# A change to a kernel

A Trainium2 kernel in raw Bass. Each change is traced through the code before it is run; then its result is given, and at the end why.

## The inputs

From the reference program:

~~~python
D_MODEL = 1024
BATCH = 1
SEQ = 256
DEPTH = 2
DEC_BATCH = 8
DEC_SEQ = 4
PAST_LEN = 2048
PAGE_SIZE = 128
N_MIXERS = 2
N_CONV_LAYERS = (DEPTH + N_MIXERS - 1) // N_MIXERS
N_RET_LAYERS = DEPTH // N_MIXERS
CONV_DIM = D_MODEL
CONV_WIDTH = 3
RET_HEADS = 4
RET_DK = D_MODEL // RET_HEADS
RET_DV = 2 * RET_DK
RET_CHUNK = 128
ROPE_BASE = 10000.0
N_MEM = 256
XA_HEADS = 4
XA_DIM = D_MODEL // XA_HEADS
XA_WIDTH = XA_HEADS * XA_DIM
N_GROUPS = 4
EXPERTS_PER_GROUP = 8
N_EXPERTS = N_GROUPS * EXPERTS_PER_GROUP
TOP_K_IN_GROUP = 2
EXPERT_FF = 256
EPS = 1e-6
CONV_MIX_W = 3 * CONV_DIM
CONV_IN = CONV_MIX_W + XA_WIDTH
CONV_OUT_IN = CONV_DIM + XA_WIDTH
RET_MIX_W = 2 * RET_HEADS * RET_DK + 2 * RET_HEADS * RET_DV
RET_IN = RET_MIX_W + XA_WIDTH
RET_OUT_IN = RET_HEADS * RET_DV + XA_WIDTH
kernel_name = 'hybrid_conv_retention_hmoe_step'
_drawn_inputs = setup_inputs
def setup_inputs(seed: int = 0) -> dict:
    key = jax.random.key(seed)
    ks = jax.random.split(key, 24)
    f32 = jnp.float32
    def nrm(k, shape, scale):
        return jax.random.normal(k, shape, f32) * scale
    return {
        'x_prompt': nrm(ks[0], (BATCH, SEQ, D_MODEL), 1.0),
        'x_sample': nrm(ks[1], (DEC_BATCH, DEC_SEQ, D_MODEL), 1.0),
        'state_conv': nrm(ks[2], (N_CONV_LAYERS, DEC_BATCH, CONV_WIDTH - 1, CONV_DIM), 1.0),
        'state_ret': nrm(ks[3], (N_RET_LAYERS, DEC_BATCH, RET_HEADS, RET_DK, RET_DV), 0.25),
        'cache_mem_k': nrm(ks[4], (DEPTH, DEC_BATCH, N_MEM, XA_HEADS, XA_DIM), 1.0),
        'cache_mem_v': nrm(ks[5], (DEPTH, DEC_BATCH, N_MEM, XA_HEADS, XA_DIM), 1.0),
        'mem_prompt': nrm(ks[6], (BATCH, N_MEM, D_MODEL), 1.0),
        'norm_mix': 1.0 + nrm(ks[7], (DEPTH, D_MODEL), 0.02),
        'norm_ffn': 1.0 + nrm(ks[8], (DEPTH, D_MODEL), 0.02),
        'mem_norm': 1.0 + nrm(ks[9], (DEPTH, D_MODEL), 0.02),
        'w_mem_kv': nrm(ks[10], (DEPTH, D_MODEL, 2 * XA_WIDTH), D_MODEL ** -0.5),
        'conv_w_in': nrm(ks[11], (N_CONV_LAYERS, D_MODEL, CONV_IN), D_MODEL ** -0.5),
        'conv_w': nrm(ks[12], (N_CONV_LAYERS, CONV_WIDTH, CONV_DIM), CONV_WIDTH ** -0.5),
        'conv_w_out': nrm(ks[13], (N_CONV_LAYERS, CONV_OUT_IN, D_MODEL), CONV_OUT_IN ** -0.5),
        'ret_w_in': nrm(ks[14], (N_RET_LAYERS, D_MODEL, RET_IN), D_MODEL ** -0.5),
        'ret_gn': 1.0 + nrm(ks[15], (N_RET_LAYERS, RET_HEADS * RET_DV), 0.02),
        'ret_w_out': nrm(ks[16], (N_RET_LAYERS, RET_OUT_IN, D_MODEL), RET_OUT_IN ** -0.5),
        'moe_w_group': nrm(ks[17], (DEPTH, D_MODEL, N_GROUPS), D_MODEL ** -0.5),
        'moe_w_router': nrm(ks[18], (DEPTH, D_MODEL, N_EXPERTS), D_MODEL ** -0.5),
        'moe_w_gate_up': nrm(ks[19], (DEPTH, N_EXPERTS, D_MODEL, 2 * EXPERT_FF), D_MODEL ** -0.5),
        'moe_w_down': nrm(ks[20], (DEPTH, N_EXPERTS, EXPERT_FF, D_MODEL), EXPERT_FF ** -0.5),
        'final_norm': 1.0 + nrm(ks[21], (D_MODEL,), 0.02),
    }
def setup_inputs(seed=0):
    import zlib
    import numpy as np
    out = dict(_drawn_inputs(seed))
    spreads = {}
    factors = {'mem_norm': 2.768, 'ret_gn': 3.099, 'final_norm': 2.752}
    for name, (base, spread) in spreads.items():
        noise = np.random.default_rng([zlib.crc32(name.encode()), seed]).standard_normal(out[name].shape)
        drawn = base * np.exp(spread * noise) if base else spread * noise
        out[name] = __import__('jax').numpy.asarray(drawn.astype(out[name].dtype))
    for name, factor in factors.items():
        out[name] = (out[name] * factor).astype(out[name].dtype)
    return out
~~~

## The kernel

This version passes the check below. Parts that the changes do not touch are left out, as marked.

~~~python
from contextlib import ExitStack
import numpy as np
import concourse.bass as bass
from concourse import mybir
F32 = mybir.dt.float32
I32 = mybir.dt.int32
U32 = mybir.dt.uint32
ALU = mybir.AluOpType
ACT = mybir.ActivationFunctionType
AX = mybir.AxisListType
P = 128
D = 1024
KD = D // P
TP, NB, NS = 256, 8, 4
TD = NB * NS
T = TP + TD
PAST = 2048
NM = 256
H = 4
DV = 512
FF = 256
NE, NG = 32, 4
EPG = NE // NG
EPS = 1e-6
SLOT = 4096
R = 7
SPILL = 6
CAP = 32
PASSES = -(-T // CAP)
# ... lines 30 to 32 left out
SPILL_DVE = {"began": 1, "selected": 2, "gated": 3, "x_out": 5, "xt_out": 7, "gates_out": 8, "silu": 9, "act": 10,
             "actT_out": 11, "rows_out": 13, "added": 21}
STEP_PE, STEP_DVE = 14, 20
BIG = 3.0e38
# ... lines 37 to 50 stand in the diff
         + [("rin", 12), ("rin", 13)]
# ... lines 52 to 55 left out
AT = {name: n for n, name in enumerate(RING)}
SPILL_AT = {("dn", (l, PACKS - 1, 1)): l for l in range(2)}
# ... lines 58 to 64 stand in the diff
        at += w
    return out, at
def parameter_columns():
    cols = [("mix0", 8), ("mix1", 8), ("ffn0", 8), ("ffn1", 8), ("mem0", 8), ("mem1", 8), ("final", 8),
# ... lines 69 to 76 left out
def build(nc, a):
    with ExitStack() as ctx:
# ... lines 79 to 81 left out
        def S(name):
            if name not in sems:
                sems[name] = ctx.enter_context(nc.semaphore(name))
            return sems[name]
# ... lines 86 to 88 left out
        xT_ = sb("xT", KD * T)
        hT_ = sb("hT", KD * T)
        small = sb("small", 96)
        arena = sb("arena", 20992)
        bank = [ctx.enter_context(nc.psum_tensor(f"bank{i}", [P, 512], F32)) for i in range(8)]
        def C(name, rows=P):
            o, w = CC[name]
            return cst[0:rows, o:o + w]
        def G(name):
            o, w = PC[name]
            return par[:, o:o + w]
        def ar(off, n):
            return arena[:, off:off + n]
        def v3(ap, k):
            return ap.rearrange("p (k t) -> p k t", k=k)
        HM1, KTO, VO, SQO, CATO, PHO, QMO = 0, 2048, 4096, 6144, 8448, 15360, 18688
        xT, hT = v3(xT_[:, :], KD), v3(hT_[:, :], KD)
        hm1 = v3(ar(HM1, KD * NM), KD)
        KT = v3(ar(KTO, 2048), 8)
        V = v3(ar(VO, 2048), 2)
        sq = v3(ar(SQO, KD * T), KD)
# ... lines 110 to 136 left out
        bn6, mv, gv = small[:, 36:48], small[:, 48:52], small[:, 52:56]
        idle = small[0:1, 62:63]
        nrm = ar(PHO + 2752, 576)
        ms, rstd = nrm[:, 0:288], nrm[:, 288:576]
        ro = [PHO]
        def rt(n, dt=F32):
# ... lines 143 to 149 stand in the diff
        gf, ng, ne, gs, es, fr = (rt(3) for _ in range(6))
        pen = v3(rt(12), 3)
        lem = rt(96).rearrange("p (b g e) -> p b g e", b=3, g=NG)
        ef, pe2, idxf = (v3(rt(6), 3) for _ in range(3))
        oh = rt(192).rearrange("p (b k e) -> p b k e", b=3, k=2)
        prod = rt(192).rearrange("p (b k e) -> p b k e", b=3, k=2)
# ... lines 156 to 174 stand in the diff
        def landed(eng, name):
            n = AT[name]
            eng.wait_ge(S(f"landed{n % R}"), 16 * (n // R + 1))
# ... lines 178 to 184 stand in the diff
            return ar(o[kind], half), ar(o[kind] + half, half)
# ... lines 186 to 191 left out
                [bank[b][:, 0:T] for b in (4, 5, 4, 5)]
# ... lines 193 to 200 stand in the diff
                l, i, part = c
                eng.wait_ge(S("gu_sum" if k == "gu" else "y_sum"), (4 if k == "gu" else 2) * (PACKS * l + i) + part + 1)
                return
            sem, v = {"kv0": ("kv_sum", 2 * (c + 1)), "kv1": ("kv_sum", 8 + 2 * (c + 1)),
# ... lines 205 to 211 left out
        def _(sp):
# ... lines 213 to 225 left out
            def spill(L):
                sp.wait_ge(S(f"npass{L}"), 1)
                more = sp.value_load(npass[0:1, L:L + 1], min_val=0, max_val=PASSES - 1)
                with sp.If(more > 0):
                    sp.wait_ge(S("y_added"), KD * PACKS * (L + 1))
                    with sp.Fori(0, more) as p:
                        with sp.Fori(0, PACKS) as i:
                            sp.wait_ge(S(f"spill_dve{L}"), p * (STEP_DVE * PACKS) + i * STEP_DVE + SPILL_DVE["began"])
                            for j in range(SPILL):
                                src = a["gu"][bass.ds(i * 4 + (L * 4 * PACKS + j), 1)] if j < 4 else \
                                    a["dn"][bass.ds(i * 2 + (L * 2 * PACKS + j - 4), 1)]
                                sp.dma_start(slot(j), src.rearrange("a p n -> p (a n)")) \
                                  .then_inc(S(f"spill_landed{L}"), 16)
                    sp.wait_ge(S(f"spilled{L}"), 1)
# ... lines 240 to 256 stand in the diff
            for name in SEQ:
# ... lines 258 to 261 left out
                if n >= R:
                    wait_used(sp, RING[n - R])
# ... lines 264 to 270 left out
        def _(pe):
            def norm_sum(name, n):
                if name in COLLECTED:
                    pe.wait_ge(S("squares_added"), COLLECTED[name] + 1)
                for k in (0, KD - 1) if name in COLLECTED else range(KD):
# ... lines 276 to 282 stand in the diff
                w = v3(landed(pe, (f"kv{i}", c)), KD)
                if c < 2:
                    for o in range(2):
                        f = (2 * mb + o) * P
                        for k in range(KD):
                            if i == 0 and j == 0 and o == 0:
                                pe.wait_ge(S("normed"), k + 1)
                            mm = pe.matmul(bank[KV_BANKS[i][j]][:, o * NM:(o + 1) * NM], w[:, k, f:f + P],
                                           src[:, k, :], start=(k == 0), stop=(k == KD - 1), skip_group_check=True)
                    mm.then_inc(S("kv_sum"), 1)
                    return
                for k in range(KD):
                    mm = pe.matmul(bank[KV_BANKS[i][j]][:, :], src[:, k, mb * P:(mb + 1) * P], w[:, k, :],
                                   start=(k == 0), stop=(k == KD - 1))
                mm.then_inc(S("kv_sum"), 1)
            def attention(i):
                pe.wait_ge(S("qmask_x"), i + 1)
                for c in range(4):
                    k2 = landed(pe, (f"kc{i}", c)).rearrange("p (b h m) -> p b h m", b=2, h=8)
                    for bi in range(2):
                        for dt in range(2):
                            for h in range(H):
                                b = 2 * c + bi
                                mm = pe.matmul(bank[0][32 * h:32 * h + 32, 0:NM],
                                               qm[:, 2 * h + dt, 32 * b:32 * b + 32], k2[:, bi, 2 * h + dt, :],
                                               start=(b == 0 and dt == 0), stop=(b == NB - 1 and dt == 1),
                                               skip_group_check=True)
# ... lines 310 to 348 left out
                for c in range(4):
# ... lines 350 to 352 left out
                    for bi in range(2):
                        for mb in range(2):
                            for h in range(H):
                                b = 2 * c + bi
                                mm = pe.matmul(bank[7][32 * h:32 * h + 32, 0:NM],
# ... lines 358 to 360 left out
                                               skip_group_check=True)
# ... lines 362 to 366 left out
            def project_out(i, kt):
                name, per = (("cout", 2), ("rout", 1))[i]
                for o in range(KD):
# ... lines 370 to 372 left out
                    if o >= 4:
                        pe.wait_ge(S("res_add"), 8 * i + o - 3)
# ... lines 375 to 418 stand in the diff
                        mm = pe.matmul(dst[n][:, :], sel[0:m, b, :], htok[b][0:m, n * 512:(n + 1) * 512],
# ... lines 420 to 460 left out
            def experts(L):
# ... lines 462 to 469 left out
                def combine(i):
# ... lines 471 to 473 left out
                    for o in range(KD):
                        if o == 1:
                            pe.wait_ge(S("actT_out"), PACKS * L + min(i + 2, PACKS))
# ... lines 477 to 483 stand in the diff
                        pe.wait_ge(S(f"npass{L}"), 1)
                        more = pe.value_load(npass[0:1, L:L + 1], min_val=0, max_val=PASSES - 1)
# ... lines 486 to 489 left out
                    for c in range(4):
# ... lines 491 to 502 stand in the diff
                    turn_gates().then_inc(S("gt_turned"), 1)
# ... lines 504 to 571 left out
            for c in range(8):
                project_in("cin", c, hT, conv_drained)
            pe.wait_ge(S("conv_out"), 8)
# ... lines 575 to 586 stand in the diff
                pe.wait_ge(S("kvar_ready"), 2 * h + half + 1)
# ... lines 588 to 606 left out
            def fold_outputs(h):
                pe.wait_ge(S("d_ocr"), h + 1)
                pe.wait_ge(S("r_std"), h + 1)
                pe.matmul(bank[4][32 * h:32 * h + 32, :], C("fold")[:, 0:TD], ocr, start=True, stop=True,
                          skip_group_check=True).then_inc(S("d_fold"), 1)
# ... lines 612 to 686 left out
            def cross_states(h):
                for f in range(2):
                    st = landed(pe, ("st", 2 * h + f)).rearrange("p (j d n) -> p j d n", j=4, d=2)
                    for dt in range(2):
                        for j in range(4):
                            b = 4 * f + j
                            pe.matmul(bank[7][32 * j:32 * j + 32, :], qm[:, 2 * h + dt, 32 * b:32 * b + 32],
                                      st[:, j, dt, :], start=(f == 0 and dt == 0), stop=(j > 0 and f == 1 and dt == 1),
                                      skip_group_check=True)
                pe.wait_ge(S("r_std"), h + 1)
                g = slice(32 * h, 32 * h + 32)
                pe.matmul(bank[7][0:TD, :], STd[g, :], vdec[g, :], start=False, stop=True,
                          skip_group_check=True).then_inc(S("d_cross"), 1)
# ... lines 700 to 729 left out
            project_in("rin", 13, hT, last_drained)
            pe.wait_ge(S("qx_out1"), 5)
            pe.wait_ge(S("d_state"), 64)
# ... lines 733 to 780 stand in the diff
                act.wait_ge(S("d_state"), 16 * h + 8 * (f + 1))
# ... lines 782 to 785 left out
            def attention(i):
                act.wait_ge(S("normed"), NORM_DONE[f"mix{i}"])
                act.activation(idle, C("eps")[0:1, :], ACT.Exp)
                for j in range(9):
# ... lines 790 to 793 left out
                    act.activation(Pm[j % 2], src[:, 0:NM], ACT.Exp, bias=nb_[:, j:j + 1], scale=1.0 / 16,
                                   accum_out=rs[:, j:j + 1]).then_inc(S("exp_done"), 1)
# ... lines 796 to 799 left out
                act.activation(od, bank[7][:, 0:NM], ACT.Copy).then_inc(S("od_out"), 1)
            def turned(i, j):
# ... lines 802 to 804 left out
                    act.wait_ge(S("pv_sum"), 4 * i + h - 1)
# ... lines 806 to 825 stand in the diff
                    act.activation(xg[:, 0:512], bank[0][:, :], ACT.Copy).then_inc(S("xg_out_a"), 1)
                def turned_out(i):
                    act.wait_ge(S("xg_turned"), 2 * PACKS * L + 2 * i + 1)
                    act.activation(xgT[:, 0:4, :], v3(bank[0][:, :], 4), ACT.Copy).then_inc(S("xt_out_a"), 1)
                picked_out(0)
                turned_out(0)
                for i in range(PACKS):
                    if i == PACKS - 1:
                        act.wait_ge(S(f"npass{L}"), 1)
                        more = act.value_load(npass[0:1, L:L + 1], min_val=0, max_val=PASSES - 1)
                    act.wait_ge(S("gu_sum"), 4 * PACKS * L + 4 * i + 4)
# ... lines 837 to 844 stand in the diff
                    act.activation(GT, bank[7][:, 0:T], ACT.Copy).then_inc(S("gt_out"), 1)
# ... lines 846 to 848 left out
                    act.activation(yo[:, 0:512], bank[5][:, :], ACT.Copy).then_inc(S("y_out_a"), 1)
# ... lines 850 to 862 left out
            for c in range(8):
# ... lines 864 to 866 left out
                act.activation(c_sb[c % 2], bank[4 * (c % 2)][:, 0:T], ACT.Copy).then_inc(S("c_out"), 1)
# ... lines 868 to 876 stand in the diff
                c = 3 * h + 1
                for q in range(2):
                    act.wait_ge(S("rin_sum"), 4 * c + q + 1)
                    act.activation(vtok[:, q, :], bank[4 + q][:, :], ACT.Copy).then_inc(S("r_vtok"), 1)
                act.wait_ge(S("rin_sum"), 4 * c + 4)
                act.activation(ocr, bank[6][:, :], ACT.Copy).then_inc(S("r_vpart"), 1)
# ... lines 883 to 915 left out
            for o in range(4):
                act.wait_ge(S("rin_sum"), 4 * 13 + o + 1)
                act.activation(qx[:, 4 + o, :], rin_banks(13)[o], ACT.Copy).then_inc(S("qx_out1"), 1)
                if o == 2:
# ... lines 920 to 926 stand in the diff
        @block.vector
        def _(dve):
            def V_(ins):
                chain(dve, "vector_chain", ins)
            def add_square(name, n, k):
                if k < 1 or k == KD - 1:
                    return
                dve.wait_ge(S("squared"), KD * NORM[name] + k + 1)
                ins = dve.tensor_tensor(sq[:, 0, 0:n], sq[:, 0, 0:n], sq[:, k, 0:n], ALU.add)
                if k < KD - 2:
                    V_(ins)
# ... lines 938 to 944 stand in the diff
                        dve.scalar_tensor_tensor(out=dst[:, k, :], in0=src[:, k, :], scalar=G(gname)[:, k:k + 1],
                                                 in1=rstd[:, 0:n], op0=ALU.mult, op1=ALU.mult) \
                           .then_inc(S("normed"), 1)
            def memory_kv():
                for j in range(4, 8):
                    dve.wait_ge(S("kv_sum"), j + 1)
                    dve.tensor_copy(V[:, j % 2, (j // 2 - 2) * 512:(j // 2 - 1) * 512], bank[j][:, :]) \
                       .then_inc(S("v_out"), 1)
            def attention(i, xo):
# ... lines 954 to 998 left out
# ... lines 999 to 1039 stand in the diff
                V_(dve.tensor_tensor(pe2, e8[:, :, 0:2], es.unsqueeze(2).to_broadcast([P, 3, 2]), ALU.mult))
                V_(dve.tensor_tensor(fr, pe2[:, :, 0], pe2[:, :, 1], ALU.add))
                V_(dve.tensor_tensor(fr, fr, gs, ALU.mult))
                V_(dve.reciprocal(fr, fr))
                V_(dve.tensor_scalar(fr, fr, 0.5, None, ALU.mult))
                V_(dve.tensor_tensor(pe2, pe2, fr.unsqueeze(2).to_broadcast([P, 3, 2]), ALU.mult))
                for k in range(2):
# ... lines 1047 to 1056 stand in the diff
                dve.tensor_copy(npass[0:1, i:i + 1], npf[0:1, :]).then_inc(S(f"npass{i}"), 1)
            def chosen_slots(e):
                return dve.tensor_tensor(onehot, C("slots").unsqueeze(1).unsqueeze(1).to_broadcast([P, 3, PK, CAP]),
# ... lines 1060 to 1070 left out
            def experts(L):
# ... lines 1072 to 1076 left out
                def picked_out(i):
                    dve.wait_ge(S("x_picked"), PACKS * L + i + 1)
                    dve.tensor_copy(xg[:, 512:1024], bank[1][:, :]).then_inc(S("xg_out_d"), 1)
                def turned_out(i):
                    dve.wait_ge(S("xg_turned"), 2 * PACKS * L + 2 * i + 2)
                    dve.tensor_copy(xgT[:, 4:8, :], v3(bank[1][:, :], 4)).then_inc(S("xt_out_d"), 1)
                def add_pack(i):
                    for o in range(KD):
# ... lines 1085 to 1090 stand in the diff
                dve.wait_ge(S("gated"), PACKS * L + 1)
# ... lines 1092 to 1183 left out
            for c in range(8):
# ... lines 1185 to 1208 left out
                dve.tensor_tensor(cat[:, c, :], y, bk[2], ALU.mult).then_inc(S("conv_out"), 1)
            dve.wait_ge(S("conv_out"), 8)
# ... lines 1211 to 1217 stand in the diff
            V_(dve.memset(qm_, 0.0))
            cos, sin = C("cos"), C("sin")
# ... lines 1220 to 1242 left out
            for h in range(H):
# ... lines 1244 to 1269 left out
                for q in range(2):
                    dve.wait_ge(S("r_oturn"), 2 * h + q + 1)
                    dst = cat[:, 4 * h:4 * h + 4, q * P:(q + 1) * P]
# ... lines 1273 to 1280 left out
            for e in range(4):
                dst = cat[:, 0:16, TP:T].rearrange("p (h e) t -> p h e t", e=4)[:, :, e, :]
# ... lines 1283 to 1288 left out
            states_out(H - 1, 3)
# ... lines 1290 to 1296 stand in the diff
        @block.gpsimd
        def _(pool):
            def store_memory():
                pool.wait_ge(S("kt_out"), 4)
                pool.dma_start(a["out_mk"][0], KT).then_inc(S("keys_stored0"), 16)
                pool.wait_ge(S("v_out"), 4)
                pool.dma_start(a["out_mv"][0].rearrange("(m p) n -> p m n", p=P), V).then_inc(S("values_stored0"), 16)
# ... lines 1304 to 1309 stand in the diff
                pool.wait_ge(S("y_added"), KD * PACKS * L + KD * PACKS)
# ... lines 1311 to 1316 left out
            pool.dma_start(a["out_cvp"], cvp).then_inc(S("conv_stored"), 16)
            pool.dma_start(a["out_cvs"], cvs).then_inc(S("conv_stored"), 16)
            pool.wait_ge(S("conv_stored"), 32)
            route(0)
# ... lines 1321 to 1327 stand in the diff
            pool.tensor_tensor(gv[:, 0:1], mv[:, 1:2], C("neghalf")[:, 0:1], ALU.pow).then_inc(S("r_pow"), 1)
            route(1)
            experts(1)
            for q in range(2):
                ks = slice(4 * q, 4 * q + 4)
                pool.wait_ge(S("normed"), NORM_DONE["final"] - 4 + 4 * q)
# ... lines 1334 to 1379 left out
    row, tok = i // TD, i % TD
# ... lines 1381 to 1386 left out
    tok = np.arange(3)[None, :] * P + i[:, None]
# ... lines 1388 to 1403 left out
    o["cout"] = tiles(x["conv_w_out"][0], 16, 2)
# ... lines 1405 to 1434 left out
    mv = r["out_mv"].reshape(2, 1, NM, H, 256)
# ... lines 1436 to 1450 left out
~~~

## The check

Each version is built for the chip and then run in the instruction-level simulator with its race detector on. The run must end, and the outputs must be finite and agree with the reference within bounds. A version can fail by a data race, a semaphore race, a deadlock, NaN or inf, wrong values, a read of memory that it has not written, or a refusal by the build. The simulator fills memory that was never written with NaN and refuses most reads of bytes that still belong to an earlier tile.

## Change 1, to the kernel above

~~~diff
--- before.py
+++ after.py
@@ -37,14 +37,14 @@
 BLK = [(0, 128), (128, 128), (256, 32)]
 LOGG = [float(np.log1p(-np.exp2(-5.0 - h))) for h in range(H)]
 SEQ_A = ([("kv0", c) for c in range(4)] + [("cin", c) for c in range(8)] + [("kc0", c) for c in range(4)]
-         + [("vc0", c) for c in range(4)] + [("cout", c) for c in range(4)] + [("kv1", c) for c in (0, 1)])
-VALUES_IN = {2: 2, 4: 3}
+         + [("vc0", c) for c in range(4)] + [("cout", c) for c in range(4)] + [("kv1", 0)])
+MEMORY_IN = {1: 1, 3: 2, 5: 3}
 def pack_sequence(l):
     out = []
     for i in range(PACKS):
         out += [("gu", (l, i, c)) for c in range(4)]
-        if l == 0 and i in VALUES_IN:
-            out.append(("kv1", VALUES_IN[i]))
+        if l == 0 and i in MEMORY_IN:
+            out.append(("kv1", MEMORY_IN[i]))
         out += [("dn", (l, i, n)) for n in range(2)]
     return out
 SEQ_B = ([x for h in range(H) for x in [("rin", 3 * h + c) for c in range(3)] + [("st", 2 * h + f) for f in range(2)]]
@@ -58,7 +58,7 @@
 def constant_columns():
     cols = [("ident", P), ("ones", P), ("tri", P), ("iota", NE), ("cos", T), ("sin", T),
             ("decay", H * 2 * P), ("dmask", TD), ("inner", H * NS), ("tail", 2 * H), ("kvm", 2 * H), ("fold", P),
-            ("neghalf", 2), ("eps", 1), ("valid", 3), ("thr", PASSES - 1), ("slots", CAP)]
+            ("neghalf", 3), ("eps", 1), ("valid", 3), ("thr", PASSES - 1), ("slots", CAP)]
     at, out = 0, {}
     for n, w in cols:
         out[n] = (at, w)
@@ -143,7 +143,8 @@
             x = ar(ro[0], n)
             ro[0] += n
             return x if dt == F32 else x.bitcast(dt)
-        rl = v3(rt(108), 3)
+        rlx = v3(rt(120), 3)
+        rl = rlx[:, :, 0:NG + NE]
         lgp, gm8, em8, e8 = (v3(rt(24), 3) for _ in range(4))
         gi8, ei8 = (v3(rt(24, U32), 3) for _ in range(2))
         g4 = v3(rt(12), 3)
@@ -156,19 +157,22 @@
         M, Gm = v3(rt(96), 3), v3(rt(96), 3)
         cmx, cgt, npf = rt(1), rt(PASSES - 1), rt(1)
         rk = v3(rt(3 * NE), 3)
-        wr_sb = rt(288)
+        wr_sb, lpart = rt(288), rt(288)
+        ms3, rstd3 = rt(3), rt(3)
         npass = small[:, 60:62].bitcast(I32)
-        ROUTE = 1408
-        assert ro[0] <= PHO + ROUTE and PHO + ROUTE + SLOT <= 20992
-        htok = [ar(CATO + 1024 * i, 1024) for i in range(3)]
-        yo = ar(CATO + 3072, 1024)
+        ROUTE = 1728
+        assert ro[0] <= PHO + ROUTE and PHO + ROUTE + 3072 <= 20992
+        XGO = CATO + 2048 + SLOT
+        htok_ = v3(ar(PHO + ROUTE, 3072), 3)
+        htok = [htok_[:, b, :] for b in range(3)]
+        yo, xg = ar(CATO, 1024), ar(CATO + 1024, 1024)
         onehot = ar(SQO, 3 * P).rearrange("p (b c s) -> p b c s", b=3, c=PK)
         gated = ar(SQO + 384, 3 * P).rearrange("p (b c s) -> p b c s", b=3, c=PK)
         onehot_m, gated_m = v3(ar(SQO, 3 * P), 3), v3(ar(SQO + 384, 3 * P), 3)
         act_, tg = ar(SQO + 768, FF), ar(SQO + 1024, FF)
         actT = v3(ar(SQO + 1280, FF), 2)
         GT = ar(SQO + (KD - 1) * T, T)
-        xgT, xg = v3(ar(CATO + 4096, 1024), KD), ar(CATO + 5120, 1024)
+        xgT = v3(ar(XGO, 1024), KD)
         xgT_x, xg_x = v3(ar(HM1, 1024), KD), ar(HM1 + 1024, 1024)
         def slot(s):
             return ring[:, s * SLOT:(s + 1) * SLOT]
@@ -178,7 +182,7 @@
             return slot(n % R)
         def beside(name):
             half = SLOT // 2
-            o = (PHO + ROUTE, KTO, PHO + ROUTE)
+            o = (CATO + 2048, KTO, CATO + 2048)
             kind = EXTRA[name]
             if kind == 3:
                 return hT_[:, 0:half], ar(HM1, half)
@@ -193,8 +197,9 @@
         counts = {}
         block = ctx.enter_context(nc.Block())
         NORM = {"mem": 0, "mix0": 1, "ffn0": 2, "mix1": 3, "ffn1": 4, "final": 5}
-        COLLECTED = {"mix0": 0, "ffn0": 1, "ffn1": 2}
-        NORM_DONE = {"mem": 16, "mix0": 24, "ffn0": 32, "mix1": 40, "ffn1": 48, "final": 56}
+        COLLECTED = {"mix0": 0}
+        SUMS = {"mem": 0, "mix0": 1, "mix1": 2, "final": 3}
+        NORM_DONE = {"mem": 16, "mix0": 24, "mix1": 32, "final": 40}
         def wait_used(eng, name):
             k, c = name
             if k in ("gu", "dn"):
@@ -240,17 +245,16 @@
             def load_beside(name):
                 l = name[1][0]
                 kind = EXTRA[name]
-                if kind < 2:
+                if kind == 1:
                     sp.wait_ge(S("dec_pv"), 4 * l + 4)
                 if kind == 1:
                     sp.wait_ge(S("keys_stored1"), 16)
                     sp.wait_ge(S("values_stored1"), 16)
                 if kind in (0, 2):
-                    sp.wait_ge(S("conv_stored"), 32)
-                    sp.wait_ge(S("normed"), NORM_DONE[f"ffn{l}"])
+                    sp.wait_ge(S("proj"), KD * (l + 1))
                 if kind == 3:
                     sp.wait_ge(S("ret_stored"), 16 * H)
-                    sp.wait_ge(S("h_turned"), 12)
+                    sp.wait_ge(S("h_turned"), 2 * KD)
                 src, dst = source(name), beside(name)
                 for q in range(2):
                     sp.dma_start(dst[q], src[:, q * (SLOT // 2):(q + 1) * (SLOT // 2)]).then_inc(S(f"beside{kind}"), 16)
@@ -276,7 +280,7 @@
                     pe.wait_ge(S("squared"), KD * NORM[name] + k + 1)
                     mm = pe.matmul(bank[7][:, 0:n], C("ones"), sq[:, k, 0:n], start=(k == 0), stop=(k == KD - 1))
                 mm.then_inc(S("sumsq"), 1)
-            KV_BANKS = ((0, 1, 2, 3, 4, 5, 6, 7), (4, 7, 0, 1, 4, 7, 4, 7))
+            KV_BANKS = ((0, 1, 2, 3, 4, 5, 6, 7), (3, 4, 4, 7, 4, 7, 4, 7))
             def memory_kv(i, j):
                 c, mb = divmod(j, 2)
                 src = (hm0, hm1)[i]
@@ -375,44 +379,70 @@
                     for k in range(kt):
                         mm = pe.matmul(bank[1 + o % 4][:, 0:T], w[:, k, :], cat[:, k, :],
                                        start=(k == 0), stop=(k == kt - 1))
-                    mm.then_inc(S("proj"), 1)
-                norm_sum(f"ffn{i}", T)
+                        if k == kt - 1:
+                            mm.then_inc(S("proj"), 1)
+                        if o and k == kt // 2:
+                            partial_logits(i, o - 1)
+                            turn_scaled(i, o - 1)
+                        if o == KD - 1 and k == 3 * kt // 4:
+                            partial_sums(i)
+                last_sums(i)
+            def partial_logits(i, k):
+                wr = v3(wr_sb, KD)
+                if k == 0:
+                    pe.wait_ge(S("router_in"), 16 * (i + 1))
+                pe.wait_ge(S("scaled"), KD * i + k + 1)
+                pe.matmul(bank[6][0:NG + NE, 0:T], wr[:, k, :], hT[:, k, :], start=(k == 0), stop=(k == KD - 2),
+                          skip_group_check=True).then_inc(S("partial"), 1)
+            def turn_scaled(i, k):
+                if k >= 2:
+                    pe.wait_ge(S("htok_out_a"), KD * i + k - 1)
+                    pe.wait_ge(S("htok_out_d"), KD * i + k - 1)
+                for b, (t0, n) in enumerate(BLK):
+                    mm = pe.transpose(bank[5 + 2 * (k % 2)][0:n, b * P:(b + 1) * P], hT[:, k, t0:t0 + n], C("ident"))
+                mm.then_inc(S("h_turned"), 1)
+            def partial_sums(i):
+                E = NG + NE
+                pe.wait_ge(S("squares_added"), i + 2)
+                for b, (t0, n) in enumerate(BLK):
+                    pe.matmul(bank[0][0:n, 40 * b + E:40 * b + E + 1], sq[:, 0, t0:t0 + n], C("ones")[:, 0:1],
+                              start=True, stop=False, skip_group_check=True)
+                pe.wait_ge(S("partial_out"), i + 1)
+                for b, (t0, n) in enumerate(BLK):
+                    pe.matmul(bank[0][0:n, 40 * b:40 * b + E], lpart[0:E, t0:t0 + n], C("ident", E)[:, 0:E],
+                              start=True, stop=False, skip_group_check=True)
+            def last_sums(i):
+                E, k = NG + NE, KD - 1
+                wr = v3(wr_sb, KD)
+                pe.wait_ge(S("scaled"), KD * i + KD)
+                for b, (t0, n) in enumerate(BLK):
+                    mm = pe.matmul(bank[0][0:n, 40 * b:40 * b + E], hT[:, k, t0:t0 + n], wr[:, k, :],
+                                   start=False, stop=True, skip_group_check=True)
+                mm.then_inc(S("logits"), 1)
+                pe.wait_ge(S("squared"), KD * NORM[f"ffn{i}"] + KD)
+                for b, (t0, n) in enumerate(BLK):
+                    mm = pe.matmul(bank[0][0:n, 40 * b + E:40 * b + E + 1], sq[:, k, t0:t0 + n], C("ones")[:, 0:1],
+                                   start=False, stop=True, skip_group_check=True)
+                mm.then_inc(S("ffn_sums"), 1)
+                turn_scaled(i, k)
             def route(i):
-                pe.wait_ge(S("router_in"), 16 * (i + 1))
-                wr = v3(wr_sb, KD)
-                for b, (t0, n) in enumerate(BLK):
-                    for k in range(KD):
-                        if b == 0:
-                            pe.wait_ge(S("normed"), NORM_DONE[f"ffn{i}"] - KD + k + 1)
-                        mm = pe.matmul(bank[6][0:n, b * 36:b * 36 + 36], hT[:, k, t0:t0 + n], wr[:, k, :],
-                                       start=(k == 0), stop=(k == KD - 1))
-                mm.then_inc(S("logits"), 1)
-                for j in range(6):
-                    b, half = divmod(j, 2)
-                    t0, n = BLK[b]
-                    if j >= 4:
-                        pe.wait_ge(S("htok_out"), 6 * i + j - 3)
-                    for k in range(4):
-                        mm = pe.transpose(bank[j % 4][0:n, k * P:(k + 1) * P], hT[:, 4 * half + k, t0:t0 + n],
-                                          C("ident"))
-                    mm.then_inc(S("h_turned"), 1)
                 if i == 0:
                     memory_kv(1, 0)
+                pe.wait_ge(S("htok_out_a"), KD * (i + 1))
                 pe.wait_ge(S("chosen"), i + 1)
-                for b in range(3):
-                    for bb in range(b + 1):
-                        mm = pe.matmul(bank[5][:, b * NE:(b + 1) * NE], C("tri") if bb == b else C("ones"),
-                                       M[:, bb, :], start=(bb == 0), stop=(bb == b))
-                for bb in range(3):
-                    mm = pe.matmul(bank[5][:, 3 * NE:4 * NE], C("ones"), M[:, bb, :], start=(bb == 0), stop=(bb == 2))
+                pe.matmul(bank[5][:, 0:3 * NE], C("tri"), M, start=True, stop=False, skip_group_check=True)
+                for b in (1, 2):
+                    for bb in range(b):
+                        mm = pe.matmul(bank[5][:, b * NE:(b + 1) * NE], C("ones"), M[:, bb, :], start=False,
+                                       stop=(bb == b - 1), skip_group_check=True)
                 mm.then_inc(S("ranks"), 1)
                 if i == 0:
                     memory_kv(1, 1)
-                pe.wait_ge(S("htok_out"), 6 * (i + 1))
-                if i == 0:
-                    memory_kv(1, 2)
-                    memory_kv(1, 3)
-                    pe.wait_ge(S("kv1_out"), 4)
+            def count_chosen():
+                for bb in range(3):
+                    mm = pe.matmul(bank[5][:, 3 * NE:4 * NE], C("ones"), M[:, bb, :], start=(bb == 0), stop=(bb == 2),
+                                   skip_group_check=True)
+                mm.then_inc(S("counted"), 1)
             def picked(sel, dst):
                 for n in range(2):
                     for b, (t0, m) in enumerate(BLK):
@@ -477,7 +507,9 @@
                         if o >= 3:
                             pe.wait_ge(S("y_added"), KD * PACKS * L + KD * i + o - 2)
                         spread(o).then_inc(S("spread"), 1)
+                pe.wait_ge(S("htok_scaled"), 3 * (L + 1))
                 pick(0)
+                count_chosen()
                 turn_x(0)
                 for i in range(PACKS):
                     if i == PACKS - 1:
@@ -491,12 +523,14 @@
                         gate_up_chunk(c, gate_up_landed(L, i, c), xgT).then_inc(S("gu_sum"), 1)
                     if i + 1 < PACKS:
                         pick(i + 1)
-                    if L == 0 and i in VALUES_IN:
-                        j = 2 * VALUES_IN[i]
+                    if L == 0 and i == 0:
+                        pe.wait_ge(S("kv1_out"), 2)
+                    if L == 0 and i in MEMORY_IN:
+                        j = 2 * MEMORY_IN[i]
                         memory_kv(1, j)
                         pe.wait_ge(S("gt_out"), i)
                         memory_kv(1, j + 1)
-                        pe.wait_ge(S("values1_out"), j - 2)
+                        pe.wait_ge(S("kv1_out"), j + 2)
                     pe.wait_ge(S("gated"), PACKS * L + i + 1)
                     if i:
                         pe.wait_ge(S("gt_out"), PACKS * L + i)
@@ -575,12 +609,11 @@
             pe.wait_ge(S("qx_out0"), 8)
             attention(0)
             project_out(0, 16)
-            pe.wait_ge(S("ms_out"), 3)
             route(0)
             experts(0)
-            pe.wait_ge(S("values1_out"), 4)
+            pe.wait_ge(S("kv1_out"), 8)
             norm_sum("mix1", T)
-            pe.wait_ge(S("ms_out"), 4)
+            pe.wait_ge(S("ms_out"), 3)
             dec_t = slice(TP, T)
             def state_quad(h, n):
                 half, dt = divmod(n, 2)
@@ -733,48 +766,58 @@
             pe.wait_ge(S("d_out"), 1)
             attention(1)
             project_out(1, 24)
-            pe.wait_ge(S("ms_out"), 5)
             route(1)
             experts(1)
             norm_sum("final", T)
         @block.scalar
         def _(act):
             def squares(name, src, n, ready):
-                if NORM[name]:
-                    act.wait_ge(S("sumsq"), NORM[name])
+                if SUMS[name]:
+                    act.wait_ge(S("sumsq"), SUMS[name])
                 act.activation(idle, C("eps")[0:1, :], ACT.Sqrt)
                 for k in range(KD):
                     ready(k)
                     act.activation(sq[:, k, 0:n], src[:, k, :], ACT.Square).then_inc(S("squared"), 1)
-                act.wait_ge(S("sumsq"), NORM[name] + 1)
-                if NORM[name]:
-                    act.wait_ge(S("normed"), NORM_DONE[name] - (16 if name == "mem" else 8))
+                act.wait_ge(S("sumsq"), SUMS[name] + 1)
+                if SUMS[name]:
+                    act.wait_ge(S("normed"), NORM_DONE[name] - 8)
                 act.activation(ms[:, 0:n], bank[7][:, 0:n], ACT.Sqrt, scale=1.0 / D, bias=C("eps")) \
                    .then_inc(S("ms_out"), 1)
-                if name in ("ffn0", "ffn1"):
-                    act.activation(idle, C("eps")[0:1, :], ACT.Exp)
+            def rows_out(i, k):
+                if k == 0 and i == 0:
+                    act.wait_ge(S("conv_stored"), 32)
+                act.wait_ge(S("h_turned"), KD * i + k + 1)
+                act.activation(htok_[:, 0:2, k * P:(k + 1) * P], v3(bank[5 + 2 * (k % 2)][:, 0:2 * P], 2), ACT.Copy) \
+                   .then_inc(S("htok_out_a"), 1)
+            def residual_squares(i):
+                for k in range(KD):
+                    if k:
+                        rows_out(i, k - 1)
+                    if k == KD - 1:
+                        act.wait_ge(S("partial"), (KD - 1) * (i + 1))
+                        act.activation(lpart[0:NG + NE, :], bank[6][0:NG + NE, 0:T], ACT.Copy) \
+                           .then_inc(S("partial_out"), 1)
+                    act.wait_ge(S("res_add"), KD * i + k + 1)
+                    act.activation(sq[:, k, :], xT[:, k, :], ACT.Square).then_inc(S("squared"), 1)
             def memory_kv():
                 for j in range(4):
                     act.wait_ge(S("kv_sum"), j + 1)
                     act.activation(KT[:, 2 * j:2 * j + 2, :], v3(bank[j][:, :], 2), ACT.Copy).then_inc(S("kt_out"), 1)
-            def keys_ahead():
-                act.wait_ge(S("keys_stored0"), 16)
-                for j in range(4):
-                    act.wait_ge(S("kv_sum"), 8 + j + 1)
-                    act.activation(KT[:, 2 * j:2 * j + 2, :], v3(bank[(4, 7, 0, 1)[j]][:, :], 2), ACT.Copy) \
-                       .then_inc(S("kv1_out"), 1)
-                act.wait_ge(S("kv1_out"), 4)
-                act.dma_start(a["out_mk"][1], KT) \
-                    .then_inc(S("keys_stored1"), 16)
-            def values_ahead(c):
+            def memory_ahead(c):
+                if c == 0:
+                    act.wait_ge(S("keys_stored0"), 16)
                 if c == 2:
                     act.wait_ge(S("values_stored0"), 16)
-                for j in (2 * c - 4, 2 * c - 3):
-                    act.wait_ge(S("kv_sum"), 12 + j + 1)
-                    act.activation(V[:, j % 2, (j // 2) * 512:(j // 2 + 1) * 512],
-                                   bank[(4, 7)[j % 2]][:, :], ACT.Copy).then_inc(S("values1_out"), 1)
+                for j in (2 * c, 2 * c + 1):
+                    act.wait_ge(S("kv_sum"), 8 + j + 1)
+                    dst = KT[:, 2 * j:2 * j + 2, :] if c < 2 else v3(V[:, j % 2, (c - 2) * 512:(c - 1) * 512], 2)
+                    act.activation(dst, v3(bank[(3, 4, 4, 7, 4, 7, 4, 7)[j]][:, :], 2), ACT.Copy) \
+                       .then_inc(S("kv1_out"), 1)
+                if c == 1:
+                    act.wait_ge(S("kv1_out"), 4)
+                    act.dma_start(a["out_mk"][1], KT).then_inc(S("keys_stored1"), 16)
                 if c == 3:
-                    act.wait_ge(S("values1_out"), 4)
+                    act.wait_ge(S("kv1_out"), 8)
                     act.dma_start(a["out_mv"][1].rearrange("(m p) n -> p m n", p=P), V) \
                         .then_inc(S("values_stored1"), 16)
             def store_state(h, f):
@@ -806,20 +849,21 @@
                 act.activation(PT[h % 2][:, :, tb * P:(tb + 1) * P], v3(bank[3 + j % 2][:, 0:256], 2), ACT.Copy) \
                    .then_inc(S("pt_out"), 1)
             def route(i):
-                for j in range(6):
-                    b, half = divmod(j, 2)
-                    n = BLK[b][1]
-                    act.wait_ge(S("h_turned"), 6 * i + j + 1)
-                    act.activation(htok[b][0:n, half * 512:(half + 1) * 512], bank[j % 4][0:n, :], ACT.Copy) \
-                       .then_inc(S("htok_out"), 1)
+                rows_out(i, KD - 1)
+                act.wait_ge(S("htok_out_a"), KD * (i + 1))
+                act.wait_ge(S("htok_out_d"), KD * (i + 1))
+                act.wait_ge(S("rstd_tok"), i + 1)
+                for b, (t0, n) in enumerate(BLK):
+                    act.activation(htok[b][0:n, :], htok[b][0:n, :], ACT.Copy, scale=rstd3[0:n, b:b + 1]) \
+                       .then_inc(S("htok_scaled"), 1)
                 act.wait_ge(S("g_max"), i + 1)
                 for b in range(3):
                     act.activation(g4[:, b, :], rl[:, b, 0:NG], ACT.Exp, bias=ng[:, b:b + 1],
-                                   accum_out=gs[:, b:b + 1]).then_inc(S("g_exp"), 1)
+                                   scale=rstd3[:, b:b + 1], accum_out=gs[:, b:b + 1]).then_inc(S("g_exp"), 1)
                 act.wait_ge(S("e_max"), i + 1)
                 for b in range(3):
                     act.activation(e8[:, b, :], em8[:, b, :], ACT.Exp, bias=ne[:, b:b + 1],
-                                   accum_out=es[:, b:b + 1]).then_inc(S("e_exp"), 1)
+                                   scale=rstd3[:, b:b + 1], accum_out=es[:, b:b + 1]).then_inc(S("e_exp"), 1)
             def experts(L):
                 def picked_out(i):
                     act.wait_ge(S("x_picked"), PACKS * L + i + 1)
@@ -837,8 +881,8 @@
                     act.activation(tg, bank[2][:, 0:FF], ACT.Tanh, scale=0.5).then_inc(S("tanh"), 1)
                     if i + 1 < PACKS:
                         picked_out(i + 1)
-                    if L == 0 and i in VALUES_IN:
-                        values_ahead(VALUES_IN[i])
+                    if L == 0 and i in MEMORY_IN:
+                        memory_ahead(MEMORY_IN[i])
                     act.wait_ge(S("gt_turned"), PACKS * L + i + 1)
                     if i:
                         act.wait_ge(S("spread"), KD * PACKS * L + KD * i)
@@ -868,9 +912,9 @@
                 act.wait_ge(S("cin_sum"), 4 * c + 4)
                 act.activation(qx[:, c, :], bank[4 * (c % 2) + 3][:, 0:T], ACT.Copy).then_inc(S("qx_out0"), 1)
             attention(0)
-            squares("ffn0", xT, T, lambda k: act.wait_ge(S("res_add"), k + 1))
+            residual_squares(0)
             route(0)
-            keys_ahead()
+            memory_ahead(0)
             experts(0)
             squares("mix1", xT, T, lambda k: act.wait_ge(S("y_added"), KD * (PACKS - 1) + k + 1))
             for h in range(H):
@@ -920,7 +964,7 @@
                     store_state(H - 1, 0)
             store_state(H - 1, 1)
             attention(1)
-            squares("ffn1", xT, T, lambda k: act.wait_ge(S("res_add"), 8 + k + 1))
+            residual_squares(1)
             route(1)
             experts(1)
             squares("final", xT, T, lambda k: act.wait_ge(S("y_added"), KD * PACKS + KD * (PACKS - 1) + k + 1))
@@ -938,7 +982,7 @@
                 else:
                     ins.then_inc(S("squares_added"), 1)
             def norm(name, src, dests, n):
-                dve.wait_ge(S("ms_out"), NORM[name] + 1)
+                dve.wait_ge(S("ms_out"), SUMS[name] + 1)
                 V_(dve.reciprocal(rstd[:, 0:n], ms[:, 0:n]))
                 for dst, gname in dests:
                     for k in range(KD):
@@ -999,41 +1043,63 @@
                 dve.wait_ge(S("pv_out"), 4 * i + 4)
                 dve.nop().then_inc(S("cat_ready"), 1)
             def residual(i):
+                V_(dve.memset(rlx, 0.0))
+                V_(dve.memset(lgp, -BIG))
+                V_(dve.memset(ms3, 1.0))
                 for o in range(KD):
+                    if o:
+                        rows_out(i, o - 1)
                     dve.wait_ge(S("proj"), 8 * i + o + 1)
                     dve.tensor_tensor(xT[:, o, :], xT[:, o, :], bank[1 + o % 4][:, 0:T], ALU.add) \
                        .then_inc(S("res_add"), 1)
-                    add_square(f"ffn{i}", T, o - 1)
+                    dve.wait_ge(S("res_add"), 8 * i + o + 1)
+                    dve.tensor_scalar(hT[:, o, :], xT[:, o, :], G(f"ffn{i}")[:, o:o + 1], None, ALU.mult) \
+                       .then_inc(S("scaled"), 1)
+                    add_square(f"ffn{i}", T, o)
+            def rows_out(i, k):
+                dve.wait_ge(S("h_turned"), KD * i + k + 1)
+                dve.tensor_copy(htok[2][0:TD, k * P:(k + 1) * P], bank[5 + 2 * (k % 2)][0:TD, 2 * P:3 * P]) \
+                   .then_inc(S("htok_out_d"), 1)
             def route(i):
-                V_(dve.memset(rl, 0.0))
-                V_(dve.memset(lgp, -BIG))
+                E = NG + NE
+                tok = v3(bank[0][:, 0:80], 2)
                 dve.wait_ge(S("logits"), i + 1)
-                V_(dve.tensor_copy(rl[:, 0:2, :], v3(bank[6][:, 0:72], 2)))
-                V_(dve.tensor_copy(rl[0:32, 2, :], bank[6][0:32, 72:108]))
+                V_(dve.tensor_copy(rlx[:, 0:2, 0:E], tok[:, :, 0:E]))
+                V_(dve.tensor_copy(rlx[0:TD, 2, 0:E], bank[0][0:TD, 80:80 + E]))
                 V_(dve.tensor_copy(lgp[:, :, 0:NG], rl[:, :, 0:NG]))
                 for b in range(3):
                     V_(dve.max(gm8[:, b, :], lgp[:, b, :]))
                     V_(dve.max_index(gi8[:, b, :], gm8[:, b, :], lgp[:, b, :]))
-                dve.tensor_scalar(ng, gm8[:, :, 0], -1.0, None, ALU.mult).then_inc(S("g_max"), 1)
+                dve.wait_ge(S("ffn_sums"), i + 1)
+                V_(dve.tensor_scalar(ms3[:, 0:2], tok[:, :, E], 1.0 / D, EPS, ALU.mult, ALU.add))
+                dve.tensor_scalar(ms3[0:TD, 2:3], bank[0][0:TD, 80 + E:81 + E], 1.0 / D, EPS, ALU.mult, ALU.add) \
+                   .then_inc(S("ms_tok"), 1)
+                rows_out(i, KD - 1)
                 V_(dve.tensor_copy(gf, gi8[:, :, 0]))
                 V_(dve.tensor_tensor(pen, C("iota")[:, 0:NG].unsqueeze(1).to_broadcast([P, 3, NG]),
                                      gf.unsqueeze(2).to_broadcast([P, 3, NG]), ALU.is_equal))
                 V_(dve.tensor_scalar(pen, pen, -1.0, BIG, ALU.add, ALU.mult))
-                for b in range(3):
-                    V_(dve.tensor_tensor(lem[:, b], rl[:, b, NG:].rearrange("p (g e) -> p g e", g=NG),
-                                         pen[:, b, :].unsqueeze(2).to_broadcast([P, NG, EPG]), ALU.add))
+                V_(dve.tensor_tensor(lem, rl[:, :, NG:].rearrange("p b (g e) -> p b g e", g=NG),
+                                     pen.unsqueeze(3).to_broadcast([P, 3, NG, EPG]), ALU.add))
                 lemf = lem.rearrange("p b g e -> p b (g e)")
                 for b in range(3):
                     V_(dve.max(em8[:, b, :], lemf[:, b, :]))
                     V_(dve.max_index(ei8[:, b, :], em8[:, b, :], lemf[:, b, :]))
-                dve.tensor_scalar(ne, em8[:, :, 0], -1.0, None, ALU.mult).then_inc(S("e_max"), 1)
                 V_(dve.tensor_copy(ef, ei8[:, :, 0:2]))
-                for k in range(2):
-                    V_(dve.tensor_tensor(oh[:, :, k, :], C("iota").unsqueeze(1).to_broadcast([P, 3, NE]),
-                                         ef[:, :, k].unsqueeze(2).to_broadcast([P, 3, NE]), ALU.is_equal))
+                V_(dve.tensor_tensor(oh, C("iota").unsqueeze(1).unsqueeze(1).to_broadcast([P, 3, 2, NE]),
+                                     ef.unsqueeze(3).to_broadcast([P, 3, 2, NE]), ALU.is_equal))
                 V_(dve.tensor_tensor(M, oh[:, :, 0, :], oh[:, :, 1, :], ALU.add))
                 dve.tensor_tensor(M, M, C("valid").unsqueeze(2).to_broadcast([P, 3, NE]), ALU.mult) \
                    .then_inc(S("chosen"), 1)
+                dve.wait_ge(S("ranks"), i + 1)
+                V_(dve.scalar_tensor_tensor(out=rk, in0=v3(bank[5][:, 0:96], 3), scalar=1.0, in1=M,
+                                            op0=ALU.add, op1=ALU.mult))
+            def gates_known(i):
+                dve.wait_ge(S("rstd_tok"), i + 1)
+                dve.scalar_tensor_tensor(out=ng, in0=gm8[:, :, 0], scalar=-1.0, in1=rstd3, op0=ALU.mult, op1=ALU.mult) \
+                   .then_inc(S("g_max"), 1)
+                dve.scalar_tensor_tensor(out=ne, in0=em8[:, :, 0], scalar=-1.0, in1=rstd3, op0=ALU.mult, op1=ALU.mult) \
+                   .then_inc(S("e_max"), 1)
                 dve.wait_ge(S("e_exp"), 3 * i + 3)
                 dve.wait_ge(S("g_exp"), 3 * i + 3)
                 V_(dve.reciprocal(es, es))
@@ -1047,10 +1113,8 @@
                     V_(dve.tensor_tensor(prod[:, :, k, :], oh[:, :, k, :],
                                          pe2[:, :, k].unsqueeze(2).to_broadcast([P, 3, NE]), ALU.mult))
                 V_(dve.tensor_tensor(Gm, prod[:, :, 0, :], prod[:, :, 1, :], ALU.add))
-                dve.wait_ge(S("ranks"), i + 1)
-                V_(dve.scalar_tensor_tensor(out=rk, in0=v3(bank[5][:, 0:96], 3), scalar=1.0, in1=M,
-                                            op0=ALU.add, op1=ALU.mult))
             def passes_known(i):
+                dve.wait_ge(S("counted"), i + 1)
                 V_(dve.tensor_reduce(cmx[0:1, :], bank[5][0:1, 96:128], AX.X, ALU.max))
                 V_(dve.tensor_scalar(cgt[0:1, :], C("thr")[0:1, :], cmx[0:1, 0:1], None, ALU.is_lt))
                 V_(dve.tensor_reduce(npf[0:1, :], cgt[0:1, :], AX.X, ALU.add))
@@ -1085,6 +1149,7 @@
                         dve.wait_ge(S("spread"), KD * PACKS * L + KD * i + o + 1)
                         add_rows(o).then_inc(S("y_added"), 1)
                 select(0)
+                gates_known(L)
                 gates(0)
                 passes_known(L)
                 picked_out(0)
@@ -1211,7 +1276,6 @@
             dve.wait_ge(S("qx_out0"), 8)
             attention(0, 8)
             residual(0)
-            norm("ffn0", xT, ((hT, "ffn0"),), T)
             route(0)
             experts(0)
             norm("mix1", xT, ((hT, "mix1"),), T)
@@ -1290,7 +1354,6 @@
             dve.wait_ge(S("qx_out1"), 5)
             attention(1, 16)
             residual(1)
-            norm("ffn1", xT, ((hT, "ffn1"),), T)
             route(1)
             experts(1)
             norm("final", xT, ((hT, "final"),), T)
@@ -1304,6 +1367,8 @@
             def route(i):
                 pool.wait_ge(S("cat_ready"), i + 1)
                 pool.dma_start(wr_sb, a["wr"][i]).then_inc(S("router_in"), 16)
+                pool.wait_ge(S("ms_tok"), i + 1)
+                pool.tensor_tensor(rstd3, ms3, C("neghalf"), ALU.pow).then_inc(S("rstd_tok"), 1)
             def experts(L):
                 pool.wait_ge(S(f"npass{L}"), 1)
                 more = pool.value_load(npass[0:1, L:L + 1], min_val=0, max_val=PASSES - 1)
@@ -1321,7 +1386,7 @@
             experts(0)
             for h in range(H):
                 pool.wait_ge(S("r_var"), h + 1)
-                pool.tensor_tensor(gv[:, 0:2], mv[:, 1:4:2], C("neghalf"), ALU.pow).then_inc(S("r_pow"), 1)
+                pool.tensor_tensor(gv[:, 0:2], mv[:, 1:4:2], C("neghalf")[:, 0:2], ALU.pow).then_inc(S("r_pow"), 1)
                 pool.wait_ge(S("r_s1out"), 2 * h + 2)
                 pool.dma_start(a["out_rp"][h], s1).then_inc(S("ret_stored"), 16)
             pool.wait_ge(S("r_var"), H + 1)
~~~

### Trace

1. Hunks in order.
 - `SEQ_A` and `MEMORY_IN` move kv1 chunks 1..3 into packs 1, 3, 5. `neghalf` becomes 3 wide.
 - `rlx` is 3x40. `lpart`, `ms3` and `rstd3` are new. `htok_` moves to PHO+1728, `yo`/`xg` to CATO, `xgT` to XGO, and the `beside` halves to CATO+2048.
 - `SUMS` replaces the `sumsq` numbering, and `NORM_DONE` shrinks.
 - PE: `KV_BANKS[1]` changes. `project_out` interleaves `partial_logits` (bank 6), `turn_scaled` (banks 5/7) and `partial_sums` (bank 0). `last_sums` finishes bank 0. `route` ranks go in bank 5, with `count_chosen` later.
 - ACT: `residual_squares`, `rows_out`, `memory_ahead`, token scaling.
 - DVE: `scaled`, `rows_out`, the router on raw logits, `gates_known`.
 - Pool: `rstd3` by `pow`.

2. Space. The assert needs PHO+1728+3072 = 15360+4800 = 20160, at most 20992. XGO = 8448+2048+4096 = 14592, and `xgT` ends at 15616, 256 columns into PHO. The first carved `rt` tensors begin at PHO (`rlx` 120, then `lgp`, `gm8`, ...). Does writing `xgT` destroy them? The old layout had `xgT` at CATO+4096. `PHO` is 15360, so `xgT` covers PHO+0..255: `rlx` 0..119 (unless left-out `rt` calls come first), `lgp`, `gm8`, `em8`, `e8`, `gi8` and part of `ei8`. Of these, `rlx`, `gm8`, `em8` and `e8` are read by `gates_known` and by ACT's exps.

3. Again: 8448+2048 = 10496, and 10496+4096 = 14592. Adding 1024 gives 15616, so the overlap of 256 columns with PHO is real. Lines 110 to 136 do not change `PHO`, and `ro = [PHO]` is printed. Is it ordered? ACT's `route` finishes its exps before `experts` issues `turned_out(0)`. DVE's `gates_known` precedes its own `turned_out(0)`, which writes `xgT[:, 4:8]`, the upper 512 columns, the only half reaching PHO (15104..15615). It waits `e_exp` and `g_exp`, then reads `e8` into `pe2`, before `picked_out(0)` and that write. The raw logits are dead by then, and layer 1 memsets `rlx` and `lgp` again. The overlap is ordered by DVE's sequence and waits. Whatever else the first `rt` names hold is dead scratch.

4. Residual loop for deadlock, i=0. At o=1 PE issues `partial_logits(0)` after `scaled` 1, then `turn_scaled(0)` gives `h_turned` 1. DVE at o=1 waits `h_turned` 1, and ACT `rows_out(0)` waits the same. DVE at o=0 waits on another engine only for `proj` 1. At o=6 DVE's `add_square(…,6)` waits `squared` 16+7. ACT k=6 needs `h_turned` 6, issued inside PE's o=6, and `res_add` 7. At o=7, `partial_sums` wants `squares_added` 2 (DVE o=6) and `partial_out` 1, which needs `partial` 7, issued at kt/2 just before. `last_sums` wants `scaled` 8, then `squared` 24; ACT k=7 needs only `h_turned` 7 and `res_add` 8. The loop advances.

5. Route chain. `turn_scaled(7)` gives `h_turned` 8, and both `rows_out(7)` run. `ms_tok` goes to Pool, then `rstd_tok`, then ACT scales to `htok_scaled` 3, and `pick(0)` passes. `g_max` and `e_max` come from `gates_known` after `select(0)`, which needs only ranks. PE ranks need `chosen` and `htok_out_a` 8. No cycle appears among printed lines.

6. kv1 banks: j=0 is bank 3, last read by residual o=6, closed by `scaled` 8. j=1 is bank 4, closed likewise. j=2 reuses bank 4 after `kv1_out` 2; j=3 is bank 7 after `gt_out`; later pairs follow `kv_out` waits of j+2, i.e. `kv1_out` 4, 6, 8. `kv_sum` thresholds 8+j+1 keep issue order.

7. Sharing of banks 5/7: ACT reads columns 0:256 while DVE reads partitions 0:32, columns 256:384, of the same bank, both released by one `h_turned`. Nothing orders them. Likewise `logits` frees DVE to read bank 0 while PE still writes column 36. The Trainium skill's PSUM page calls same bank and quadrant use by two engines a collision, reads included. The bytes are disjoint, and whether the race detector objects by bank is not shown.

8. Written bits in bank 0. `partial_sums` issues, for b=0,1,2, a matmul at column 40b+36 with `start=True, stop=False`, then for b=0,1,2 columns 40b..40b+35, again `start=True`. Does each start spare the other columns? The skill's PSUM page says a first matmul clears the bits of the whole 2 KiB bank on the quadrants it writes, leaving data, and that a later matmul without it overwrites where bits are clear.
 - After the sums, quadrants 1-3 keep bits at column 76 only and quadrant 0 at 116 only.
 - lpart b=0 clears those and sets 0:36; b=1 clears again and sets 40:76; b=2 (32 partitions) clears quadrant 0 and sets 80:116.
 - Final bits: quadrant 0 has 80:116, quadrants 1-3 have 40:76, and columns 36, 76 and 116 have none.

9. `last_sums` uses `start=False`. For b=0, columns 0:36 are clear everywhere, so hT chunk 7 overwrites the sum of chunks 0..6. For b=1, rows 0..31 are overwritten and rows 32..127 add correctly. For b=2 it adds. At columns 36, 76 and 116 the chunk-7 squares overwrite the sums of seven chunks for every token. `skip_group_check=True` silences the group check and changes no bits.

10. Effect: block 0 and part of block 1 choose experts from one eighth of the logit. `ms3` = chunk-7 sum/1024 + EPS, about an eighth of the true mean, so `rstd3` is near 2.8 times too large for all tokens. It scales `htok` and the gates. Everything stays positive and finite, and no later line restores the missing sums.

11. Weighing: the lost accumulations in bank 0 happen on every schedule and lead to finite wrong outputs. The shared-bank accesses of step 7 would be met earlier if flagged, but they touch disjoint bytes. Deadlock and space close. The forecast is wrong values from repeated starts inside one bank, with a bank conflict second.

Verdict before the run: it gives wrong values (chance of passing: 7 in 100).

### Result

The version failed with a data race.

~~~text
PsumBankConflict: PSUM bank conflict (core 0): Activation READ(bank5) and the earlier DVE READ(bank5) both use PSUM bank 5, partitions 0-31, and nothing orders them: the earlier instruction is DVE instruction #192 and engine Activation is only synchronized with DVE instructions through #191.
Prior Instruction I-5958 : DVE TensorCopy wait:S[h_turned]>=1 out=[dt.float32@arena_set+19136:[[20992, 32], [1, 128]]] in=[dt.float32@bank5_set+256:[[512, 32], [1, 128]]]  update:S[htok_out_d]++1
Current Instruction I-4997 : ACT Activation wait:S[h_turned]>=1 out=[dt.float32@arena_set+17088:[[20992, 128], [1024, 2], [1, 128]]] in=[dt.float32@bank5_set:[[512, 128], [1, 256]], 0, 1, 0] func=ActivationFunctionType.Copy  update:S[htok_out_a]++1
~~~

## Trying a fix

Step 7 found it: Activation's I-4997 and DVE's I-5958 (#192) read bank5, partitions 0-31, after the same `h_turned` >= 1. Its bank 0 overlap needs order too. Steps 8 and 9's repeated starts, a separate fault, are mended alongside. Waiting on `htok_out_a` also inherits ACT's `conv_stored`.

~~~diff
--- before.py
+++ after.py
@@ -407,9 +407,9 @@
                 for b, (t0, n) in enumerate(BLK):
                     pe.matmul(bank[0][0:n, 40 * b + E:40 * b + E + 1], sq[:, 0, t0:t0 + n], C("ones")[:, 0:1],
-                              start=True, stop=False, skip_group_check=True)
+                              start=(b == 0), stop=False, skip_group_check=True)
                 pe.wait_ge(S("partial_out"), i + 1)
                 for b, (t0, n) in enumerate(BLK):
                     pe.matmul(bank[0][0:n, 40 * b:40 * b + E], lpart[0:E, t0:t0 + n], C("ident", E)[:, 0:E],
-                              start=True, stop=False, skip_group_check=True)
+                              start=False, stop=False, skip_group_check=True)
             def last_sums(i):
                 E, k = NG + NE, KD - 1
@@ -1059,4 +1059,5 @@
             def rows_out(i, k):
                 dve.wait_ge(S("h_turned"), KD * i + k + 1)
+                dve.wait_ge(S("htok_out_a"), KD * i + k + 1)
                 dve.tensor_copy(htok[2][0:TD, k * P:(k + 1) * P], bank[5 + 2 * (k % 2)][0:TD, 2 * P:3 * P]) \
                    .then_inc(S("htok_out_d"), 1)
@@ -1065,4 +1066,5 @@
                 tok = v3(bank[0][:, 0:80], 2)
                 dve.wait_ge(S("logits"), i + 1)
+                dve.wait_ge(S("ffn_sums"), i + 1)
                 V_(dve.tensor_copy(rlx[:, 0:2, 0:E], tok[:, :, 0:E]))
                 V_(dve.tensor_copy(rlx[0:TD, 2, 0:E], bank[0][0:TD, 80:80 + E]))
@@ -1071,5 +1073,4 @@
                     V_(dve.max(gm8[:, b, :], lgp[:, b, :]))
                     V_(dve.max_index(gi8[:, b, :], gm8[:, b, :], lgp[:, b, :]))
-                dve.wait_ge(S("ffn_sums"), i + 1)
                 V_(dve.tensor_scalar(ms3[:, 0:2], tok[:, :, E], 1.0 / D, EPS, ALU.mult, ALU.add))
                 dve.tensor_scalar(ms3[0:TD, 2:3], bank[0][0:TD, 80 + E:81 + E], 1.0 / D, EPS, ALU.mult, ALU.add) \
~~~

ACT's `rows_out(k)` needs `h_turned` and earlier `res_add` counts, never DVE's matching copy, so the new wait closes no cycle. `ffn_sums` needs ACT's last square, which precedes both `route` bodies. In bank 0 the one start covers all 128 partitions; later writes find clear bits in disjoint columns and overwrite, then `last_sums` adds. The remaining risk is an unseen conflict over the moved buffers or in left-out expert code; passing is more likely than not. Chance of passing: 73 in 100.

The patched version passed the check.

The pass confirms that the patched waits and starts satisfy the check together; no hunk was run alone, and the patched version was not run on a chip. The wait on `htok_out_a` cures the bank conflict by ordering the two reads. It gives up their overlap, and the wait on `ffn_sums`, now before the logit copies, keeps those copies and the group maxima behind the square sums. The step's work stays split between ACT and DVE.

## Why change 1 failed

The rule is PSUM access by bank and 32-partition quadrant: two engines may not touch one unordered, reads included, as the Trainium skill's PSUM page states. In the kernel before change 1 ACT alone copied the transposes out, and ScalarE's queue is strict FIFO. The page measures ScalarE-read against VectorE-read as `PSUM_COLLISION`, status 1004, mostly with wrong data, at disjoint columns too.

For the second fault, the page allows one start per bank and quadrant while groups there are open.

The trace in hindsight. Step 7 found the exact pair and said "Nothing orders them", then left it with "The bytes are disjoint, and whether the race detector objects by bank is not shown". The PSUM page says disjoint columns still collide, and the result counts this PSUM bank conflict as a data race. Step 11 discounted the pair again because "they touch disjoint bytes", which is true but no excuse, though it placed the pair earlier. The first trip, in `rows_out(0, 0)`, precedes `partial_sums` at o=7, so the bank conflict should have ranked first and the wrong values second.

Step 7 also named DVE reading bank 0 after `logits` while PE writes its square sums there. The patched version waits for `ffn_sums` before the first of those reads.

Steps 8 and 9 recount correctly against the PSUM page: repeated `start=True` loses partial sums. It is a second fault, whose wrong values were not run. In the patched version only the first square sum starts, with `start=(b == 0)`, and the `lpart` matmuls use `start=False`, so no later start clears an open sum.

Step 4's "needs only `h_turned` 7 and `res_add` 8" is false: ACT at k=7 also waits for `partial` 7 before that square. PE issues the seventh partial before `last_sums`, so no cycle follows. In step 6, `kv_out` should read `kv1_out`.

To carry over. When two engines touch one PSUM bank, compare the 32-partition quadrants that each reads or writes. Where they share a quadrant, find the wait that orders the two; disjoint columns do not excuse a missing one.
